# A change to a kernel

A Trainium2 kernel in raw Bass. Each change is traced through the code before it is run; then its result is given, and at the end why.

## The inputs

From the reference program:

~~~python
D_MODEL = 1024
BATCH = 1
SEQ = 1024
DEPTH = 1
DEC_BATCH = 1
DEC_SEQ = 2048
PAST_LEN = 128
D_MIX = D_MODEL
D_ATT = D_MIX // 2
D_POOL = D_MIX - D_ATT
N_HEADS = 8
QK_NOPE = 64
QK_ROPE = 32
V_DIM = D_ATT // N_HEADS
Q_LORA = 384
KV_LORA = 256
ROPE_THETA = 10000.0
Q_BLOCK = 128
POOL_WINDOWS = (2, 4, 8, 16)
N_POOL_GROUPS = len(POOL_WINDOWS)
POOL_GROUP = D_POOL // N_POOL_GROUPS
N_EXPERTS = 16
CAPACITY_FACTOR = 2
EXPERT_FF = 1024
D_IN = Q_LORA + KV_LORA + QK_ROPE + D_POOL
N_MOD = 6
EPS = 1e-6
kernel_name = "hymba_mla_pool_ec_moe_adaln_encoder"
_drawn_inputs = setup_inputs
def setup_inputs(seed: int = 0) -> dict:
    key = jax.random.key(seed)
    ks = jax.random.split(key, 20)
    f32 = jnp.float32
    L = DEPTH
    def nrm(k, shape, scale):
        return jax.random.normal(k, shape, f32) * scale
    mod_offset = jnp.array([0.0, 0.0, 1.0, 0.0, 0.0, 1.0], f32)[None, :, None]
    b_ada = (nrm(ks[5], (L, N_MOD, D_MODEL), 0.02) + mod_offset).reshape(L, N_MOD * D_MODEL)
    return {
        "x_prompt": nrm(ks[0], (BATCH, SEQ, D_MODEL), 1.0),
        "x_sample": nrm(ks[1], (DEC_BATCH, DEC_SEQ, D_MODEL), 1.0),
        "c_prompt": nrm(ks[2], (BATCH, D_MODEL), 1.0),
        "c_sample": nrm(ks[3], (DEC_BATCH, D_MODEL), 1.0),
        "w_ada": nrm(ks[4], (L, D_MODEL, N_MOD * D_MODEL), 0.1 * D_MODEL ** -0.5),
        "b_ada": b_ada,
        "w_in": nrm(ks[6], (L, D_MODEL, D_IN), D_MODEL ** -0.5),
        "q_norm_g": 1.0 + nrm(ks[7], (L, Q_LORA), 0.02),
        "kv_norm_g": 1.0 + nrm(ks[8], (L, KV_LORA), 0.02),
        "w_uq": nrm(ks[9], (L, Q_LORA, N_HEADS * (QK_NOPE + QK_ROPE)), Q_LORA ** -0.5),
        "w_ukv": nrm(ks[10], (L, KV_LORA, N_HEADS * (QK_NOPE + V_DIM)), KV_LORA ** -0.5),
        "w_pool": nrm(ks[11], (L, N_POOL_GROUPS, POOL_GROUP, POOL_GROUP), POOL_GROUP ** -0.5),
        "pool_scale": 1.0 + nrm(ks[12], (L, D_POOL), 0.1),
        "w_out": nrm(ks[13], (L, D_MIX, D_MODEL), D_MIX ** -0.5),
        "w_router": nrm(ks[14], (L, D_MODEL, N_EXPERTS), D_MODEL ** -0.5),
        "w_gate": nrm(ks[15], (L, N_EXPERTS, D_MODEL, EXPERT_FF), D_MODEL ** -0.5),
        "w_up": nrm(ks[16], (L, N_EXPERTS, D_MODEL, EXPERT_FF), D_MODEL ** -0.5),
        "w_down": nrm(ks[17], (L, N_EXPERTS, EXPERT_FF, D_MODEL), EXPERT_FF ** -0.5),
        "final_norm_g": 1.0 + nrm(ks[18], (D_MODEL,), 0.02),
    }
def setup_inputs(seed=0):
    import zlib
    import numpy as np
    out = dict(_drawn_inputs(seed))
    spreads = {}
    factors = {'q_norm_g': 8.0, 'kv_norm_g': 8.0, 'final_norm_g': 8.386, 'pool_scale': 5.114}
    for name, (base, spread) in spreads.items():
        noise = np.random.default_rng([zlib.crc32(name.encode()), seed]).standard_normal(out[name].shape)
        drawn = base * np.exp(spread * noise) if base else spread * noise
        out[name] = __import__('jax').numpy.asarray(drawn.astype(out[name].dtype))
    for name, factor in factors.items():
        out[name] = (out[name] * factor).astype(out[name].dtype)
    return out
~~~

## The kernel

This version passes the check below. Parts that the changes do not touch are left out, as marked.

~~~python
from contextlib import ExitStack
import numpy as np
import concourse.bass as bass
from concourse import mybir
F32 = mybir.dt.float32
F32R = mybir.dt.float32r
BF16 = mybir.dt.bfloat16
I32 = mybir.dt.int32
ALU = mybir.AluOpType
ACT = mybir.ActivationFunctionType
AX = mybir.AxisListType.X
P = 128
BANK = 512
D = 1024
KD = D // P
SEQS = (1024, 2048)
STARTS = (0, 1024)
TOKENS = sum(SEQS)
TILES = TOKENS // P
TILE0 = (0, SEQS[0] // P)
QL, KVL, ROPE, DP = 384, 256, 32, 512
D_IN = QL + KVL + ROPE + DP
HEADS, NOPE, VD = 8, 64, 64
QK = NOPE + ROPE
KQ, KKV = QL // P, KVL // P
KC = KQ + KKV
E = 16
FF = 1024
KF = FF // P
CAPS = tuple(2 * s // E for s in SEQS)
CT = tuple(c // P for c in CAPS)
EPS = 1e-6
WINDOWS = (2, 4, 8, 16)
QUADS, QUAD = 4, 32
def sequence(sem, start=0):
# ... lines 36 to 42 left out
    before, used = [], []
    def __init__(self, nc, ctx, stage):
        self.nc, self.ctx, self.stage = nc, ctx, stage
        Pools.before, Pools.used = Pools.used, []
    def sb(self, name, shape, dt=F32):
        return self.ctx.enter_context(self.nc.sbuf_tensor(f"{self.stage}_{name}", shape, dt))
    def ps(self, name, shape=(P, BANK), dt=F32):
        return self.ctx.enter_context(self.nc.psum_tensor(f"{self.stage}_{name}", list(shape), dt))
    def sem(self, name):
        s = self.ctx.enter_context(self.nc.semaphore(f"{self.stage}_{name}"))
        Pools.used.append(s.num)
        return s
    def clear_last(self, pool):
        nums = sorted(Pools.before)
        while nums:
            n = 1
            while n < len(nums) and nums[n] == nums[0] + n:
                n += 1
            pool.sem_clear(range(nums[0], nums[0] + n))
            nums = nums[n:]
# ... lines 63 to 71 left out
        bias = m.sb("bias", [2, 6 * D])
        rows = m.sb("rows", [2, 6 * D])
# ... lines 74 to 81 left out
        turned = m.sem("turned")
        cols_done = m.sem("cols_done")
        gates_stored = m.sem("gates_stored")
        block = ctx.enter_context(nc.Block())
        w_ada = w["w_ada"][0].rearrange("(p k) n -> p k n", k=KD)
        @block.sync
        def _(sp):
            for g, name in enumerate(("c_prompt", "c_sample")):
                sp.dma_start(ct[:, g, :], w[name][0].rearrange("(p k) -> p k", k=KD)).then_inc(small_in, 16)
            for n in range(NCH):
                if n == 1:
                    sp.dma_start(bias[:, :], w["b_ada"][0].partition_broadcast(2)).then_inc(bias_in, 16)
                    sp.dma_start(keep["ident"][:, :], w["k_ident"]).then_inc(bias_in, 16)
                if n >= RING:
                    sp.wait_ge(chunk_done, n - RING + 1)
                sp.dma_start(wa[:, n % RING], w_ada[:, :, n * BANK:(n + 1) * BANK]).then_inc(w_in[n % RING], 16)
            sp.wait_ge(rows_done, NCH)
            for a, part in enumerate((2, 5)):
                for g in range(2):
                    at = (2 * a + g) * D
                    sp.dma_start(w["s_gates"][0:1, at:at + D],
                                 rows[g:g + 1, part * D:(part + 1) * D]).then_inc(gates_stored, 16)
            sp.wait_ge(gates_stored, 64)
        @block.gpsimd
        def _(pool):
            m.clear_last(pool)
        @block.scalar
        def _(act):
            act.wait_ge(small_in, 32)
            nc.scalar.activation(cs[:], ct[:], ACT.Silu).then_inc(silu_done, 1)
        @block.tensor
        def _(pe):
            pe.wait_ge(silu_done, 1)
            for n in range(NCH):
                pe.wait_ge(w_in[n % RING], 16 * (n // RING + 1))
                if n >= 2:
                    pe.wait_ge(rows_done, n - 1)
                for k in range(KD):
                    mm = nc.tensor.matmul(r_ps[n % 2][0:2, :], cs[:, :, k], wa[:, n % RING, k, :],
                                          start=(k == 0), stop=(k == KD - 1))
                mm.then_inc(chunk_done, 1)
            pe.wait_ge(bias_in, 32)
            pe.wait_ge(rows_done, NCH)
            for i, j in enumerate(COLS):
                half = i // (2 * KD)
                c = 2 * (i % (2 * KD))
                mm = nc.tensor.transpose(c_ps[half][:, c:c + 2], rows[:, j * P:(j + 1) * P], keep["ident"][0:2, 0:2])
                mm.then_inc(turned, 1)
        @block.vector
        def _(dve):
            dve.wait_ge(bias_in, 32)
            for n in range(NCH):
                dve.wait_ge(chunk_done, n + 1)
                part = slice(n * BANK, (n + 1) * BANK)
                nc.vector.tensor_tensor(rows[:, part], r_ps[n % 2][0:2, :], bias[:, part], ALU.add).then_inc(rows_done, 1)
            for half, first in enumerate((0, 3 * KD)):
                dve.wait_ge(turned, 2 * KD * (half + 1))
                for g in range(2):
                    cols = c_ps[half][:, 0:4 * KD].rearrange("p (k g) -> p g k", g=2)[:, g, :]
                    nc.vector.tensor_copy(keep["modc"][:, g, first:first + KD], cols[:, 0:KD]).then_inc(cols_done, 1)
                    nc.vector.tensor_scalar(keep["modc"][:, g, first + KD:first + 2 * KD], cols[:, KD:2 * KD], 1.0,
                                            None, ALU.add).then_inc(cols_done, 1)
def in_proj(nc, w, keep):
    TB = 2
    UG = DP // P // TB
    NB = TILES // TB
    T = TB * P
# ... lines 149 to 151 left out
        wh = m.sb("wh", [P, KD, D_IN], F32R)
        wl = m.sb("wl", [P, KD, D_IN], F32R)
# ... lines 154 to 157 left out
        hh = m.sb("hh", [P, 2, KD, T], F32R)
        hl = m.sb("hl", [P, 2, KD, T], F32R)
        rope = m.sb("rope", [P, TILES, 2, ROPE])
        ms = m.sb("ms", [P, NB, TB])
# ... lines 162 to 168 left out
        eps = m.sb("eps", [P, 1])
# ... lines 170 to 175 left out
        w_lo_done = m.sem("w_lo_done")
        x_loaded = [m.sem(f"x_loaded{i}") for i in range(2)]
        rope_loaded = m.sem("rope_loaded")
        eps_set = m.sem("eps_set")
# ... lines 180 to 186 left out
        h_lo_done = m.sem("h_lo_done")
# ... lines 188 to 200 left out
        block = ctx.enter_context(nc.Block())
# ... lines 202 to 238 left out
        def _(pool):
            m.clear_last(pool)
            for b in range(NB):
                pool.wait_ge(x_rstd, b + 1)
                for j in range(TB):
                    nc.gpsimd.tensor_scalar(x[:, b % 2, j, :], x[:, b % 2, j, :], ms[:, b, j:j + 1], None,
                                            ALU.mult).then_inc(x_normed, 1)
# ... lines 246 to 382 left out
            def turn(b, c):
                i = KD // 2 * b + c
                if c == 0:
                    pe.wait_ge(x_normed, TB * (b + 1))
                if i >= 2:
                    pe.wait_ge(h_full, 2 * (i - 1))
                for a in range(2):
                    k = 2 * c + a
                    for j in range(TB):
                        mm = nc.tensor.transpose(t_ps[c % 2][:, (a * TB + j) * P:(a * TB + j + 1) * P],
                                                 x[:, b % 2, j, k * P:(k + 1) * P], keep["ident"][:, :])
                mm.then_inc(xt_ready, 1)
# ... lines 395 to 438 left out
def latent_proj(nc, w, keep):
    TB = BANK // P
    NB = TILES // TB
    QT, KT, VT = 8, HEADS // 2, TB
    NQ = HEADS // 2
    RT = HEADS * ROPE // P
    BANKS = 8
    SLOTS = NQ + RT + KT + VT
# ... lines 447 to 458 left out
    with ExitStack() as ctx:
# ... lines 460 to 462 left out
        gain = m.sb("gain", [P, KC])
# ... lines 464 to 478 left out
        gain_in = m.sem("gain_in")
# ... lines 480 to 484 left out
        w_lo_done = m.sem("w_lo_done")
# ... lines 486 to 492 left out
        stored = [m.sem(f"stored{i}") for i in range(SLOTS)]
# ... lines 494 to 499 left out
        block = ctx.enter_context(nc.Block())
# ... lines 501 to 680 left out
        def _(act):
# ... lines 682 to 685 left out
            for b in range(NB):
                rope = 0
                for n, (kind, i) in enumerate(ORDER):
# ... lines 689 to 703 left out
                    if kind == "v":
                        hi = out[:, slot].rearrange("p l n -> p (l n)").rearrange("p (h x) -> p h x", h=HEADS)[:, :, 0:VD]
                        src = ps[q % BANKS][:, :].rearrange("p (h x) -> p h x", h=HEADS)
                    else:
                        hi, src = out[:, slot, 0, :], ps[q % BANKS][:, :]
                    nc.scalar.activation(hi, src, ACT.Copy).then_inc(hi_done, 1)
        @block.vector
        def _(dve):
# ... lines 712 to 716 left out
            for b in range(NB):
# ... lines 718 to 720 left out
                for n, (kind, i) in enumerate(ORDER):
                    q = b * PER + n
                    slot = SLOT.get(kind, 0) + i
                    src = ps[q % BANKS][:, :]
# ... lines 725 to 744 left out
                    if kind == "v":
                        both = out[:, slot].rearrange("p l n -> p (l n)").rearrange("p (h x) -> p h x", h=HEADS)
                        hi, lo = both[:, :, 0:VD], both[:, :, VD:]
                        src = src.rearrange("p (h x) -> p h x", h=HEADS)
# ... lines 749 to 751 left out
def attention(nc, w, keep, g):
    S = SEQS[g]
    NT = S // P
# ... lines 755 to 768 left out
    with ExitStack() as ctx:
# ... lines 770 to 815 left out
        block = ctx.enter_context(nc.Block())
# ... lines 817 to 836 left out
        def _(sp):
# ... lines 838 to 841 left out
            def load_v(n, i):
                src = w["s_v"][t0:t0 + NT, :, bass.ds(n * 2 * VD, 2 * VD)]
                sp.dma_start(v[:, i].bitcast(F32), src.rearrange("t p c -> p t c")).then_inc(v_in[i], 16)
            def store(it, b):
                h, j = b // NQB % HU, b % NQB
                sp.wait_ge(att_done, it * NG + b + 1)
                sp.dma_start(w["s_att"][bass.ds((it * HU + b // NQB) * VD, VD),
                                        STARTS[g] + j * BANK:STARTS[g] + (j + 1) * BANK],
                             att[:, b % 2, :]).then_inc(att_stored[b % 2], 16)
# ... lines 851 to 1090 left out
def output_weights(nc, w, keep):
    KA = HEADS * VD // P
    with ExitStack() as ctx:
# ... lines 1094 to 1096 left out
        scale = m.sb("scale", [P, len(WINDOWS)])
# ... lines 1098 to 1105 left out
        w_lo_done = m.sem("w_lo_done")
        f_hi_done = m.sem("f_hi_done")
        f_lo_done = m.sem("f_lo_done")
        turned = m.sem("turned")
        turned_copied = m.sem("turned_copied")
        folded = m.sem("folded")
        block = ctx.enter_context(nc.Block())
        @block.sync
        def _(sp):
            sp.dma_start(wp[:], w["w_pool"][0].rearrange("g c d -> c g d")).then_inc(tabs_in, 16)
            sp.dma_start(scale[:, :], w["pool_scale"][0].rearrange("(g p) -> p g", p=P),
                         allow_slow_non_contiguous=True).then_inc(tabs_in, 16)
            for k in (*range(KA, KD), *range(KA)):
                sp.dma_start(wraw[:, k], w["w_out"][0][k * P:(k + 1) * P, :]).then_inc(w_in[k], 16)
        @block.gpsimd
        def _(pool):
            m.clear_last(pool)
            pool.wait_ge(tabs_in, 32)
            for g in range(KA):
                pool.wait_ge(w_in[KA + g], 16)
                if g >= 2:
                    pool.wait_ge(folded, g - 1)
                nc.gpsimd.tensor_scalar(scaled[:, g % 2], wraw[:, KA + g], scale[:, g:g + 1], None, ALU.mult).then_inc(w_scaled, 1)
        @block.tensor
        def _(pe):
            pe.wait_ge(tabs_in, 32)
            for g in range(KA):
                mm = nc.tensor.transpose(t_ps[:, g * P:(g + 1) * P], wp[:, g, :], keep["ident"][:, :])
            mm.then_inc(turned, 1)
            pe.wait_ge(turned_copied, 1)
            for g in range(KA):
                pe.wait_ge(w_scaled, g + 1)
                if g >= 2:
                    pe.wait_ge(f_lo_done, g - 1)
                for c in range(2):
                    mm = nc.tensor.matmul(y_ps[g % 2][:, c, :], wpt[:, g, :], scaled[:, g % 2, c * BANK:(c + 1) * BANK],
                                          start=True, stop=True)
                mm.then_inc(folded, 1)
        @block.scalar
        def _(act):
            def w_high(k):
                act.wait_ge(w_in[k], 16)
                nc.scalar.activation(keep["wo_h"][:, k, :], wraw[:, k, :], ACT.Copy).then_inc(w_hi_done, 1)
            act.wait_ge(turned, 1)
            nc.scalar.activation(wpt[:].rearrange("p g c -> p (g c)"), t_ps[:, :], ACT.Copy).then_inc(turned_copied, 1)
            for g in range(KA):
                act.wait_ge(folded, g + 1)
                nc.scalar.activation(keep["wo_h"][:, KA + g, :], y_ps[g % 2][:].rearrange("p c n -> p (c n)"),
                                     ACT.Copy).then_inc(f_hi_done, 1)
                w_high(g)
        @block.vector
        def _(dve):
            for g in range(KA):
                dve.wait_ge(f_hi_done, g + 1)
                nc.vector.tensor_tensor(keep["wo_l"][:, KA + g, :], y_ps[g % 2][:].rearrange("p c n -> p (c n)"),
                                        keep["wo_h"][:, KA + g, :].bitcast(F32), ALU.subtract).then_inc(f_lo_done, 1)
                dve.wait_ge(w_hi_done, g + 1)
                nc.vector.tensor_tensor(keep["wo_l"][:, g, :], wraw[:, g, :], keep["wo_h"][:, g, :].bitcast(F32),
                                        ALU.subtract).then_inc(w_lo_done, 1)
def out_proj(nc, w, keep):
    BLOCKS = TILES // 2
    SPLIT = TILE0[1] // 2
    KA = HEADS * VD // P
    with ExitStack() as ctx:
        m = Pools(nc, ctx, "outp")
        wh, wl = keep["wo_h"], keep["wo_l"]
# ... lines 1172 to 1182 left out
        ms = m.sb("ms", [P, 2])
        eps = m.sb("eps", [P, 1])
# ... lines 1185 to 1188 left out
        eps_set = m.sem("eps_set")
        tabs_in = m.sem("tabs_in")
        mix_in = [m.sem(f"mix_in{i}") for i in range(2)]
        x_in = [m.sem(f"x_in{i}") for i in range(2)]
# ... lines 1193 to 1199 left out
        squared = m.sem("squared")
        std_done = m.sem("std_done")
        rstd_done = m.sem("rstd_done")
# ... lines 1203 to 1210 left out
        block = ctx.enter_context(nc.Block())
# ... lines 1212 to 1221 left out
        def _(sp):
# ... lines 1223 to 1226 left out
            def body(r, g, before, last=False):
# ... lines 1228 to 1239 left out
                for u in range(2):
                    if before is not None:
                        sp.wait_ge(x1_done, 2 * r - (1 - u))
                    src = w[("x_prompt", "x_sample")[g]][0]
# ... lines 1244 to 1246 left out
        def _(pool):
            m.clear_last(pool)
            def scale(r, u):
# ... lines 1250 to 1312 left out
        def _(act):
# ... lines 1314 to 1318 left out
            def modulate(r, g):
# ... lines 1320 to 1322 left out
                for k in range(KD):
# ... lines 1324 to 1326 left out
                    nc.scalar.activation(h2[:, k, :], x_ps[:, k // 2 % 2, k % 2 * 2 * P:(k % 2 + 1) * 2 * P],
                                         ACT.Identity, bias=keep["modc"][:, g, 3 * KD + k:3 * KD + k + 1],
                                         scale=keep["modc"][:, g, 4 * KD + k:4 * KD + k + 1]).then_inc(h2_done, 1)
            def body(r, g, before, last=False):
# ... lines 1331 to 1333 left out
                for u in range(2):
# ... lines 1335 to 1338 left out
                    nc.scalar.activation(junk[:, u, :], x1[:, u, :], ACT.Square, scale=float(D) ** -0.5,
                                         accum_out=ms[:, u:u + 1]).then_inc(squared, 1)
# ... lines 1341 to 1354 left out
        def _(dve):
# ... lines 1356 to 1359 left out
            def body(r, g, before, last=False):
# ... lines 1361 to 1375 left out
                for u in range(2):
# ... lines 1377 to 1379 left out
                    nc.vector.tensor_scalar(xn[:, u, :], x1[:, u, :], ms[:, u:u + 1], None,
                                            ALU.mult).then_inc(xn_done, 1)
# ... lines 1382 to 1387 left out
            nc.vector.memset(eps[:], EPS).then_inc(eps_set, 1)
# ... lines 1389 to 1408 left out
        mm = nc.tensor.matmul(out, keep["hot"][:, e % 2, t, :], val, start=(t in (0, NP)), stop=(t in (NP - 1, TILES - 1)))
# ... lines 1410 to 1414 left out
    yield nc.vector.tensor_tensor(keep["gate"][:, e0:e1], got[:, :, :, 0], got[:, :, :, 4], ALU.add)
def selection(nc, w, keep):
    ROUNDS = 15
    WAYS = 4
    PIECES = 4
# ... lines 1420 to 1422 left out
    SLOTS = sum(CT)
# ... lines 1424 to 1426 left out
    with ExitStack() as ctx:
# ... lines 1428 to 1452 left out
        raw, wh, wl = (keep[name] for name in ("raw", "wh", "wl"))
# ... lines 1454 to 1462 left out
        w_lo_done = m.sem("w_lo_done")
        turned = m.sem("turned")
# ... lines 1465 to 1472 left out
        block = ctx.enter_context(nc.Block())
        @block.gpsimd
        def _(pool):
            m.clear_last(pool)
            for i in range(PIECES):
                part = slice(i * KD // PIECES, (i + 1) * KD // PIECES)
                pool.wait_ge(w_hi_done, i + 1)
                nc.gpsimd.tensor_tensor(wl[:, 0, part, :], raw[:, 0, part, :], wh[:, 0, part, :].bitcast(F32),
                                        ALU.subtract).then_inc(w_lo_done, 1)
            pool.wait_ge(w_lo_done, PIECES)
        @block.sync
        def _(sp):
            sp.dma_start(quads[:, :], w["k_quads"]).then_inc(quads_in, 16)
            for dst, src in ((one[:, :], w["k_one"]), (two[:, :], w["k_two"]), (below[:, :], w["k_below"]),
                             (iota[:, :], w["k_iota"][0:P].partition_broadcast(P)),
                             (first[:].rearrange("p e t -> p (e t)"), w["k_first"].partition_broadcast(P)),
                             (ids[:].rearrange("p t v -> p (t v)"), w["k_ids"])):
                sp.dma_start(dst, src).then_inc(tabs_in, 16)
            for c in range(2):
                for i, name in enumerate(("w_gate", "w_up")):
                    src = w[name][0][0, :, c * 256:(c + 1) * 256].rearrange("(k p) n -> p k n", p=P)
                    sp.dma_start(raw[:, c, :, i * 256:(i + 1) * 256], src).then_inc(raw_in[c], 16)
            for c in range(2):
                sp.wait_ge(raw_in[c], 32)
# ... lines 1497 to 1499 left out
        def _(dve):
# ... lines 1501 to 1503 left out
            dve.wait_ge(turned, 1)
# ... lines 1505 to 1576 left out
            for e in range(LISTS_FIRST):
                dve.wait_ge(moved, e + 1)
                nc.vector.tensor_copy(got[:, e].rearrange("p s v -> p (s v)"), g_ps[e][:, 0:SLOTS * V]).then_inc(got_done, 1)
# ... lines 1580 to 1583 left out
        def _(act):
            act.wait_ge(step_done, 3)
            nc.scalar.activation(aff[:], aff[:], ACT.Exp).then_inc(exp_done, 1)
            act.wait_ge(raw_in[0], 32)
            for i in range(PIECES):
                part = slice(i * KD // PIECES, (i + 1) * KD // PIECES)
                nc.scalar.activation(wh[:, 0, part, :], raw[:, 0, part, :], ACT.Copy).then_inc(w_hi_done, 1)
        @block.tensor
        def _(pe):
# ... lines 1593 to 1596 left out
            mm.then_inc(turned, 1)
# ... lines 1598 to 1620 left out
                list_products(nc, keep, g_ps[e], e).then_inc(moved, 1)
def experts(nc, w, keep):
    CHUNKS = 6
    GU = 4
    PIECES = 4
    SLOTS = sum(CT)
# ... lines 1627 to 1632 stand in the diff
        raw, wh, wl = (keep[name] for name in ("raw", "wh", "wl"))
        rows = m.sb("rows", [P, SLOTS, D])
        xf = m.sb("xf", [P, 2, C])
        xh = m.sb("xh", [P, KD, C], F32R)
        xl = m.sb("xl", [P, KD, C], F32R)
        silu = m.sb("silu", [P, 2, C])
        hf = m.sb("hf", [P, 2, C])
        hh = m.sb("hh", [P, KF, C], F32R)
        hl = m.sb("hl", [P, KF, C], F32R)
        ye = m.sb("ye", [P, SLOTS, D])
# ... lines 1643 to 1648 stand in the diff
        d_ps = [m.ps(f"d_ps{i}") for i in range(2)]
        g2_in = m.sem("g2_in")
        raw_in = [m.sem(f"raw_in{i}") for i in range(2)]
        w_hi_done = m.sem("w_hi_done")
        w_lo_done = m.sem("w_lo_done")
        gather_index = m.sem("gather_index")
        add_index = m.sem("add_index")
        gathered = [m.sem(f"gathered{i}") for i in range(SLOTS)]
        pool_waited = m.sem("pool_waited")
        sp_waited = m.sem("sp_waited")
        turned = m.sem("turned")
# ... lines 1660 to 1665 left out
        h_hi_done = m.sem("h_hi_done")
        h_lo_done = m.sem("h_lo_done")
        d_ready = m.sem("d_ready")
        ye_done = m.sem("ye_done")
        hot_done = m.sem("hot_done")
        moved = m.sem("moved")
# ... lines 1672 to 1677 stand in the diff
            body(0, False)
            with eng.Fori(1, E - 1) as e:
                body(e, False)
# ... lines 1681 to 1686 stand in the diff
        def _(sp):
            def load(e, c):
                s = c % 2
                if c < GU:
                    for i, name in enumerate(("w_gate", "w_up")):
                        src = w[name][0][bass.ds(e, 1), :, c * 256:(c + 1) * 256]
                        sp.dma_start(raw[:, s, :, i * 256:(i + 1) * 256],
                                     src.rearrange("o (k p) n -> p (o k) n", p=P)).then_inc(raw_in[s], 16)
                else:
                    src = w["w_down"][0][bass.ds(e, 1), :, (c - GU) * BANK:(c - GU + 1) * BANK]
                    src = src.rearrange("o (k p) n -> p (o k) n", p=P)
                    for i in range(2):
                        half = slice(i * KD // 2, (i + 1) * KD // 2)
                        sp.dma_start(raw[:, s, half, :], src[:, half, :]).then_inc(raw_in[s], 16)
            def body(e, last):
                after = e + 1
                for c in range(CHUNKS - 1 if last else CHUNKS):
                    if is_first(e) and c == 0:
                        continue
                    if c >= 2 or not is_first(e):
                        sp.wait_ge(w_lo_done, (e * CHUNKS + c - 1) * PIECES)
                        sp.sem_inc(sp_waited, 1)
                    else:
                        sp.wait_ge(turned, 1)
                    load(*((e, c + 1) if c + 1 < CHUNKS else (after, 0)))
            sp.wait_ge(turned, 1)
            for g in range(2):
# ... lines 1714 to 1719 stand in the diff
            def gather(e):
                nc.gpsimd.tensor_copy(to_gather[:, :].unsqueeze(1), keep["index"][:, bass.ds(e, 1), :]).then_inc(gather_index, 1)
                pool.wait_ge(gather_index, e + 1)
                pool.sem_inc(pool_waited, 1)
                for s in range(SLOTS):
                    pool.indirect_dma_start(out=rows[:, s, :], out_offset=None, in_=w["s_xn"],
                                            in_offset=bass.IndirectOffsetOnAxis(ap=to_gather[:, s:s + 1], axis=0)
                                            ).then_inc(gathered[s], 16)
            def body(e, last):
                if not last:
                    pool.wait_ge(turned, (e + 1) * KD)
                    for s in range(SLOTS):
                        pool.wait_ge(gathered[s], (e + 1) * 16)
                    gather(e + 1)
                for s in range(SLOTS):
# ... lines 1735 to 1744 stand in the diff
            gather(0)
            over_experts(pool, body)
            for s in range(SLOTS):
                pool.wait_ge(added[s], E * 16)
        @block.tensor
        def _(pe):
            def turn(e, k):
                if k == 0:
                    for s in range(SLOTS):
                        pe.wait_ge(gathered[s], (e + 1) * 16)
                if not (isinstance(e, int) and e == 0 and k < 2):
                    pe.wait_ge(x_full, (e * KD + k - 1) * 2)
                for s in range(SLOTS):
                    mm = nc.tensor.transpose(t_ps[k % 2][:, s * P:(s + 1) * P], rows[:, s, k * P:(k + 1) * P],
                                             keep["ident"][:, :])
                mm.then_inc(turned, 1)
            def body(e, last):
                for c in range(GU):
                    if c or not is_first(e):
                        pe.wait_ge(w_lo_done, (e * CHUNKS + c) * PIECES)
                    for i in range(2):
# ... lines 1766 to 1768 left out
                        if c > 0:
                            pe.wait_ge(h_full, e * KF + f - 1)
                        for ps, col in ((a_ps, i * P), (u_ps, 256 + i * P)):
                            for k in range(KD):
                                hi, lo = wh[:, c % 2, k, col:col + P], wl[:, c % 2, k, col:col + P]
# ... lines 1774 to 1777 left out
                        mm.then_inc(gu_ready, 1)
                        if is_first(e) and f >= 1:
                            for n in LIST_SLOTS[f - 1]:
                                pe.wait_ge(hot_done, n + 1)
                                if n >= 2:
                                    pe.wait_ge(got_done, n - 1)
# ... lines 1784 to 1808 stand in the diff
        def chunk_is_used(eng, e, c):
            if c < GU:
                eng.wait_ge(gu_ready, e * KF + 2 * (c + 1))
            else:
                eng.wait_ge(d_ready, e * DOWNS + (c - GU + 1) * SLOTS)
        @block.scalar
        def _(act):
            def split(e, c):
                s = c % 2
                if c >= 2 or not is_first(e):
                    act.wait_ge(raw_in[s], (e * (CHUNKS // 2) + c // 2) * 32)
                for i in range(PIECES):
                    part = slice(i * KP, (i + 1) * KP)
                    nc.scalar.activation(wh[:, s, part, :], raw[:, s, part, :], ACT.Copy).then_inc(w_hi_done, 1)
            def modulate(e, k):
                act.wait_ge(turned, e * KD + k + 1)
                if not (isinstance(e, int) and e == 0 and k < 2):
                    act.wait_ge(x_lo_done, e * KD + k - 1)
                for g, cols in enumerate((slice(0, NP), slice(NP, C))):
                    nc.scalar.activation(xf[:, k % 2, cols], t_ps[k % 2][:, cols], ACT.Identity,
                                         bias=keep["modc"][:, g, 3 * KD + k:3 * KD + k + 1],
                                         scale=keep["modc"][:, g, 4 * KD + k:4 * KD + k + 1]).then_inc(x_full, 1)
                if not is_first(e):
                    act.wait_ge(x_full, (e * KD + k + 1) * 2)
                    nc.scalar.activation(xh[:, k, :], xf[:, k % 2, :], ACT.Copy).then_inc(x_hi_done, 1)
            def body(e, last):
                for c in range(CHUNKS):
                    nxt = (e, c + 1) if c + 1 < CHUNKS else (e + 1, 0)
                    if c + 1 < CHUNKS or not last:
                        if c >= 1:
                            chunk_is_used(act, e, c - 1)
                        elif not is_first(e):
                            act.wait_ge(d_ready, e * DOWNS)
                        split(*nxt)
                    if c < GU:
                        for i in range(2):
                            f = 2 * c + i
                            act.wait_ge(gu_ready, e * KF + f + 1)
                            nc.scalar.activation(silu[:, i, :], a_ps[i][:, 0:C], ACT.Silu).then_inc(silu_done, 1)
                            act.wait_ge(h_full, e * KF + f + 1)
                            nc.scalar.activation(hh[:, f, :], hf[:, i, :], ACT.Copy).then_inc(h_hi_done, 1)
                    elif not last:
# ... lines 1851 to 1859 stand in the diff
                s = c % 2
                for i in range(PIECES):
                    part = slice(i * KP, (i + 1) * KP)
                    dve.wait_ge(w_hi_done, (e * CHUNKS + c - 1) * PIECES + i + 1)
                    nc.vector.tensor_tensor(wl[:, s, part, :], raw[:, s, part, :], wh[:, s, part, :].bitcast(F32),
                                            ALU.subtract).then_inc(w_lo_done, 1)
            def x_low(e, k):
                if is_first(e):
                    dve.wait_ge(x_full, 2 * (k + 1))
                    nc.vector.tensor_copy(xh[:, k, :], xf[:, k % 2, :]).then_inc(x_hi_done, 1)
                dve.wait_ge(x_hi_done, e * KD + k + 1)
                nc.vector.tensor_tensor(xl[:, k, :], xf[:, k % 2, :], xh[:, k, :].bitcast(F32),
                                        ALU.subtract).then_inc(x_lo_done, 1)
            def lists(f):
                if f < KF - 1:
# ... lines 1875 to 1878 left out
                if f >= 1:
                    for n in LIST_SLOTS[f - 1]:
                        dve.wait_ge(moved, n + 1)
                        nc.vector.tensor_copy(keep["got"][:, LISTS_FIRST + n].rearrange("p s v -> p (s v)"),
                                              t_ps[n % 2][:, 0:SLOTS * LIST_V]).then_inc(got_done, 1)
                if f == KF - 1:
# ... lines 1885 to 1888 left out
            def body(e, last):
                for c in range(CHUNKS):
                    if c + 1 < CHUNKS or not last:
                        split(*((e, c + 1) if c + 1 < CHUNKS else (e + 1, 0)))
                    if c < GU:
                        for i in range(2):
                            f = 2 * c + i
                            dve.wait_ge(silu_done, e * KF + f + 1)
                            nc.vector.tensor_tensor(hf[:, i, :], u_ps[i][:, 0:C], silu[:, i, :],
                                                    ALU.mult).then_inc(h_full, 1)
                            dve.wait_ge(h_hi_done, e * KF + f + 1)
                            nc.vector.tensor_tensor(hl[:, f, :], hf[:, i, :], hh[:, f, :].bitcast(F32),
# ... lines 1901 to 1989 stand in the diff
        keep[name] = ctx.enter_context(nc.sbuf_tensor(f"keep_{name}", shape, dt, side=side))
    with ExitStack() as ctx:
        moe_ctx = ctx.enter_context(ExitStack())
        tile(ctx, "ident", [P, P])
        tile(ctx, "modc", [P, 2, 6 * KD])
        tile(ctx, "index", [P, E, sum(CT)], I32)
        tile(ctx, "gate", [P, E, sum(CT)])
# ... lines 1997 to 2001 left out
        with ExitStack() as route_ctx:
            tile(route_ctx, "logits", [P, TOKENS])
            with ExitStack() as out_ctx:
                tile(out_ctx, "wo_h", [P, KD, D], F32R)
                tile(out_ctx, "wo_l", [P, KD, D], F32R)
                output_weights(nc, w, keep)
                out_proj(nc, w, keep)
            tile(moe_ctx, "raw", [P, 2, KD, BANK], side="right")
            tile(moe_ctx, "wh", [P, 2, KD, BANK], F32R, side="right")
            tile(moe_ctx, "wl", [P, 2, KD, BANK], F32R, side="right")
            tile(moe_ctx, "vals1", [P, TILE0[1], E, LIST_V], BF16, side="right")
            tile(moe_ctx, "vals2", [P, TILES - TILE0[1], E, 2, LIST_V], BF16, side="right")
            tile(moe_ctx, "place", [P, E, TILES, 2], BF16, side="right")
            tile(moe_ctx, "iota", [P, P], BF16, side="right")
            tile(moe_ctx, "hot", [P, 2, TILES, P], BF16, side="right")
# ... lines 2017 to 2024 stand in the diff
    "s_kr": [2, ROPE, TOKENS],
    "s_qn": [2, HEADS, NOPE, TOKENS],
    "s_qr": [2, HEADS, ROPE, TOKENS],
    "s_kn": [2, HEADS, NOPE, TOKENS],
    "s_v": [TILES, P, HEADS * 2 * VD],
# ... lines 2030 to 2033 left out
    "s_x": [TOKENS, D],
    "s_xn": [TOKENS, D],
}
def constants():
# ... lines 2038 to 2040 left out
    for g in range(2):
        ang = np.arange(SEQS[g], dtype=np.float32)[:, None] * inv[None, :]
        for a, f in enumerate((np.cos, np.sin)):
            t = f(ang).astype(np.float32).reshape(-1, P, ROPE // 2)
            rope[TILE0[g]:TILE0[g] + SEQS[g] // P, :, a] = np.concatenate([t, t], -1)
    out["k_rope"] = rope
    turned = rope[TILE0[1]:].reshape(SEQS[1], 2, ROPE).transpose(1, 2, 0).copy()
    turned[1, :ROPE // 2] *= -1
    out["k_rope_t"] = np.ascontiguousarray(turned.reshape(2 * ROPE, SEQS[1]))
# ... lines 2050 to 2087 left out
~~~

## The check

Each version is built for the chip and then run in the instruction-level simulator with its race detector on. The run must end, and the outputs must be finite and agree with the reference within bounds. A version can fail by a data race, a semaphore race, a deadlock, NaN or inf, wrong values, a read of memory that it has not written, or a refusal by the build. The simulator fills memory that was never written with NaN and refuses most reads of bytes that still belong to an earlier tile.

## Change 1, to the kernel above

~~~diff
--- before.py
+++ after.py
@@ -1627,6 +1627,9 @@
     C = SLOTS * P
     NP = CT[0] * P
     KP = KD // PIECES
+    R = 4
+    BLOCKS = TILES // 2
+    EARLY_BLOCKS = TILE0[1] // 2
     TURNS = ((0, 1), (2,), (3,), (4,), (5, 6), (7,))
     with ExitStack() as ctx:
         m = Pools(nc, ctx, "moe")
@@ -1643,6 +1646,10 @@
         g2 = m.sb("g2", [P, 2, D])
         to_gather = m.sb("to_gather", [P, SLOTS], I32)
         to_add = m.sb("to_add", [P, SLOTS], I32)
+        fin = raw[:].rearrange("p s k n -> p (s k n)").rearrange("p (r j d) -> p r j d", r=R, j=2)
+        gain = rows[:, 0, :]
+        ms = m.sb("ms", [P, TILES])
+        eps = m.sb("eps", [P, 1])
         a_ps = [m.ps(f"a_ps{i}") for i in range(2)]
         u_ps = [m.ps(f"u_ps{i}") for i in range(2)]
         t_ps = [m.ps(f"t_ps{i}") for i in range(2)]
@@ -1672,6 +1679,14 @@
         got_done = m.sem("got_done")
         listed = m.sem("listed")
         added = [m.sem(f"added{i}") for i in range(SLOTS)]
+        gain_in = m.sem("gain_in")
+        eps_set = m.sem("eps_set")
+        fin_in = [m.sem(f"fin_in{i}") for i in range(R)]
+        squared = m.sem("squared")
+        std_done = m.sem("std_done")
+        rstd_done = m.sem("rstd_done")
+        y_done = m.sem("y_done")
+        y_stored = [m.sem(f"y_stored{i}") for i in range(R)]
         block = ctx.enter_context(nc.Block())
         DOWNS = 2 * SLOTS
         def over_experts(eng, body):
@@ -1681,6 +1696,8 @@
             body(E - 1, True)
         LATER = E - LISTS_FIRST
         LIST_SLOTS = [range(f * LATER // (KF - 1), (f + 1) * LATER // (KF - 1)) for f in range(KF - 1)]
+        def down(last, j):
+            return (j // 2, j % 2) if last else (j % SLOTS, j // SLOTS)
         def is_first(e):
             return isinstance(e, int) and e == 0
         @block.sync
@@ -1714,6 +1731,19 @@
                 at = (2 + g) * D
                 sp.dma_start(g2[:, g, :], w["s_gates"][0, at:at + D].partition_broadcast(P)).then_inc(g2_in, 16)
             over_experts(sp, body)
+            sp.wait_ge(turned, E * KD)
+            sp.dma_start(gain, w["final_norm_g"].partition_broadcast(P)).then_inc(gain_in, 16)
+            sp.wait_ge(w_lo_done, E * CHUNKS * PIECES)
+            for b in range(BLOCKS):
+                if b == 0:
+                    sp.wait_ge(added[0], 16 * E)
+                if b == EARLY_BLOCKS:
+                    for s in range(1, SLOTS):
+                        sp.wait_ge(added[s], 16 * E)
+                if b >= R:
+                    sp.wait_ge(y_stored[b % R], 16 * (b // R))
+                src = w["s_x"][b * 2 * P:(b + 1) * 2 * P, :].rearrange("(j p) d -> p j d", p=P)
+                sp.dma_start(fin[:, b % R], src).then_inc(fin_in[b % R], 16)
         @block.gpsimd
         def _(pool):
             m.clear_last(pool)
@@ -1735,10 +1765,13 @@
                     if not is_first(e):
                         pool.wait_ge(added[s], e * 16)
                 nc.gpsimd.tensor_copy(to_add[:, :].unsqueeze(1), keep["index"][:, bass.ds(e, 1), :]).then_inc(add_index, 1)
-                pool.wait_ge(ye_done, (e + 1) * DOWNS)
+                if not last:
+                    pool.wait_ge(ye_done, (e + 1) * DOWNS)
                 pool.wait_ge(add_index, e + 1)
                 pool.sem_inc(pool_waited, 1)
                 for s in range(SLOTS):
+                    if last:
+                        pool.wait_ge(ye_done, e * DOWNS + 2 * (s + 1))
                     pool.indirect_dma_start(out=w["s_x"],
                                             out_offset=bass.IndirectOffsetOnAxis(ap=to_add[:, s:s + 1], axis=0),
                                             in_=ye[:, s, :], in_offset=None, compute_op=ALU.add).then_inc(added[s], 16)
@@ -1784,25 +1817,25 @@
                                 list_products(nc, keep, t_ps[n % 2], LISTS_FIRST + n).then_inc(moved, 1)
                 if is_first(e):
                     pe.wait_ge(got_done, LATER)
-                for n in range(2):
+                for j in range(DOWNS):
+                    s, n = down(last, j)
                     c = GU + n
-                    pe.wait_ge(w_lo_done, (e * CHUNKS + c) * PIECES)
-                    for s in range(SLOTS):
-                        j = n * SLOTS + s
-                        if not last:
-                            for k in TURNS[j]:
-                                turn(e + 1, k)
-                        if j >= 2:
-                            pe.wait_ge(ye_done, e * DOWNS + j - 1)
-                        out = d_ps[j % 2][:, :]
-                        for k in range(KF):
-                            if j == 0:
-                                pe.wait_ge(h_lo_done, e * KF + k + 1)
-                            h_hi, h_lo = hh[:, k, s * P:(s + 1) * P], hl[:, k, s * P:(s + 1) * P]
-                            nc.tensor.matmul(out, h_hi, wh[:, c % 2, k, :], start=(k == 0), stop=False)
-                            nc.tensor.matmul(out, h_hi, wl[:, c % 2, k, :], start=False, stop=False)
-                            mm = nc.tensor.matmul(out, h_lo, wh[:, c % 2, k, :], start=False, stop=(k == KF - 1))
-                        mm.then_inc(d_ready, 1)
+                    if s == 0:
+                        pe.wait_ge(w_lo_done, (e * CHUNKS + c) * PIECES)
+                    if not last:
+                        for k in TURNS[j]:
+                            turn(e + 1, k)
+                    if j >= 2:
+                        pe.wait_ge(ye_done, e * DOWNS + j - 1)
+                    out = d_ps[j % 2][:, :]
+                    for k in range(KF):
+                        if j == 0:
+                            pe.wait_ge(h_lo_done, e * KF + k + 1)
+                        h_hi, h_lo = hh[:, k, s * P:(s + 1) * P], hl[:, k, s * P:(s + 1) * P]
+                        nc.tensor.matmul(out, h_hi, wh[:, c % 2, k, :], start=(k == 0), stop=False)
+                        nc.tensor.matmul(out, h_hi, wl[:, c % 2, k, :], start=False, stop=False)
+                        mm = nc.tensor.matmul(out, h_lo, wh[:, c % 2, k, :], start=False, stop=(k == KF - 1))
+                    mm.then_inc(d_ready, 1)
             for k in range(KD):
                 turn(0, k)
             over_experts(pe, body)
@@ -1851,9 +1884,31 @@
                         for j in range((c - GU) * SLOTS, (c - GU + 1) * SLOTS):
                             for k in TURNS[j]:
                                 modulate(e + 1, k)
+            def store(b):
+                act.wait_ge(y_done, 2 * b + 2)
+                g = int(2 * b >= TILE0[1])
+                row = b * 2 * P - STARTS[g]
+                dst = w[("y_prompt", "y_sample")[g]][0][row:row + 2 * P, :].rearrange("(j p) d -> p j d", p=P)
+                act.dma_start(dst, fin[:, b % R]).then_inc(y_stored[b % R], 16)
             for k in range(KD):
                 modulate(0, k)
             over_experts(act, body)
+            act.wait_ge(eps_set, 1)
+            for b in range(BLOCKS):
+                act.wait_ge(fin_in[b % R], 16 * (b // R + 1))
+                for j in range(2):
+                    if 2 * b + j >= 2:
+                        act.wait_ge(squared, 2 * b + j - 1)
+                    nc.scalar.activation(rows[:, 1 + j, :], fin[:, b % R, j, :], ACT.Square, scale=float(D) ** -0.5,
+                                         accum_out=ms[:, 2 * b + j:2 * b + j + 1]).then_inc(squared, 1)
+                act.wait_ge(squared, 2 * b + 2)
+                nc.scalar.activation(ms[:, 2 * b:2 * b + 2], ms[:, 2 * b:2 * b + 2], ACT.Sqrt,
+                                     bias=eps[:, 0:1]).then_inc(std_done, 1)
+                if b >= 1:
+                    store(b - 1)
+            store(BLOCKS - 1)
+            for i in range(R):
+                act.wait_ge(y_stored[i], 16 * (BLOCKS // R))
         @block.vector
         def _(dve):
             def split(e, c):
@@ -1901,89 +1956,41 @@
                                                     ALU.subtract).then_inc(h_lo_done, 1)
                             if is_first(e):
                                 lists(f)
-                    else:
-                        for s in range(SLOTS):
-                            n = c - GU
-                            j = n * SLOTS + s
-                            if not last:
-                                for k in TURNS[j]:
-                                    x_low(e + 1, k)
-                            if n == 0 and not is_first(e):
-                                dve.wait_ge(added[s], e * 16)
-                            dve.wait_ge(d_ready, e * DOWNS + j + 1)
-                            nc.vector.scalar_tensor_tensor(ye[:, s, n * BANK:(n + 1) * BANK], d_ps[j % 2][:, :],
-                                                           keep["gate"][:, bass.ds(e, 1), s:s + 1].rearrange("p o s -> p (o s)"),
-                                                           g2[:, int(s >= CT[0]), n * BANK:(n + 1) * BANK],
-                                                           ALU.mult, ALU.mult).then_inc(ye_done, 1)
+                    elif not last:
+                        for j in range((c - GU) * SLOTS, (c - GU + 1) * SLOTS):
+                            for k in TURNS[j]:
+                                x_low(e + 1, k)
+                            weigh(e, last, j)
+                if last:
+                    for j in range(DOWNS):
+                        weigh(e, last, j)
+                        if j >= 2:
+                            normalise(j - 2)
+            def weigh(e, last, j):
+                s, n = down(last, j)
+                if n == 0 and not is_first(e):
+                    dve.wait_ge(added[s], e * 16)
+                dve.wait_ge(d_ready, e * DOWNS + j + 1)
+                nc.vector.scalar_tensor_tensor(ye[:, s, n * BANK:(n + 1) * BANK], d_ps[j % 2][:, :],
+                                               keep["gate"][:, bass.ds(e, 1), s:s + 1].rearrange("p o s -> p (o s)"),
+                                               g2[:, int(s >= CT[0]), n * BANK:(n + 1) * BANK],
+                                               ALU.mult, ALU.mult).then_inc(ye_done, 1)
+            def normalise(b):
+                if b == 0:
+                    dve.wait_ge(gain_in, 16)
+                dve.wait_ge(std_done, b + 1)
+                nc.vector.reciprocal(ms[:, 2 * b:2 * b + 2], ms[:, 2 * b:2 * b + 2]).then_inc(rstd_done, 1)
+                dve.wait_ge(rstd_done, b + 1)
+                for j in range(2):
+                    nc.vector.scalar_tensor_tensor(fin[:, b % R, j, :], fin[:, b % R, j, :], ms[:, 2 * b + j:2 * b + j + 1],
+                                                   gain, ALU.mult, ALU.mult).then_inc(y_done, 1)
+            nc.vector.memset(eps[:], EPS).then_inc(eps_set, 1)
             for k in range(KD):
                 x_low(0, k)
             dve.wait_ge(g2_in, 32)
             over_experts(dve, body)
-def final_norm(nc, w, keep):
-    with ExitStack() as ctx:
-        m = Pools(nc, ctx, "fin")
-        R = 4
-        BLOCKS = TILES // 2
-        gain = m.sb("gain", [P, D])
-        x = m.sb("x", [P, R, 2, D])
-        y = m.sb("y", [P, R, 2, D])
-        ms = m.sb("ms", [P, TILES])
-        eps = m.sb("eps", [P, 1])
-        gain_in = m.sem("gain_in")
-        eps_set = m.sem("eps_set")
-        x_in = [m.sem(f"x_in{i}") for i in range(R)]
-        squared = m.sem("squared")
-        std_done = m.sem("std_done")
-        rstd_done = m.sem("rstd_done")
-        y_done = m.sem("y_done")
-        stored = [m.sem(f"stored{i}") for i in range(R)]
-        block = ctx.enter_context(nc.Block())
-        @block.gpsimd
-        def _(pool):
-            m.clear_last(pool)
-        @block.sync
-        def _(sp):
-            sp.dma_start(gain[:, :], w["final_norm_g"].partition_broadcast(P)).then_inc(gain_in, 16)
-            for b in range(BLOCKS):
-                if b >= R:
-                    sp.wait_ge(y_done, 2 * (b - R + 1))
-                src = w["s_x"][b * 2 * P:(b + 1) * 2 * P, :].rearrange("(j p) d -> p j d", p=P)
-                sp.dma_start(x[:, b % R], src).then_inc(x_in[b % R], 16)
-        def store(act, b):
-            act.wait_ge(y_done, 2 * b + 2)
-            g = int(2 * b >= TILE0[1])
-            row = b * 2 * P - STARTS[g]
-            dst = w[("y_prompt", "y_sample")[g]][0][row:row + 2 * P, :].rearrange("(j p) d -> p j d", p=P)
-            act.dma_start(dst, y[:, b % R]).then_inc(stored[b % R], 16)
-        @block.scalar
-        def _(act):
-            act.wait_ge(eps_set, 1)
-            for b in range(BLOCKS):
-                act.wait_ge(x_in[b % R], 16 * (b // R + 1))
-                if b >= R:
-                    act.wait_ge(stored[b % R], 16 * (b // R))
-                for j in range(2):
-                    nc.scalar.activation(y[:, b % R, j, :], x[:, b % R, j, :], ACT.Square, scale=float(D) ** -0.5,
-                                         accum_out=ms[:, 2 * b + j:2 * b + j + 1]).then_inc(squared, 1)
-                act.wait_ge(squared, 2 * b + 2)
-                nc.scalar.activation(ms[:, 2 * b:2 * b + 2], ms[:, 2 * b:2 * b + 2], ACT.Sqrt,
-                                     bias=eps[:, 0:1]).then_inc(std_done, 1)
-                if b >= 1:
-                    store(act, b - 1)
-            store(act, BLOCKS - 1)
-            for i in range(R):
-                act.wait_ge(stored[i], 16 * (BLOCKS // R))
-        @block.vector
-        def _(dve):
-            nc.vector.memset(eps[:], EPS).then_inc(eps_set, 1)
-            dve.wait_ge(gain_in, 16)
-            for b in range(BLOCKS):
-                dve.wait_ge(std_done, b + 1)
-                nc.vector.reciprocal(ms[:, 2 * b:2 * b + 2], ms[:, 2 * b:2 * b + 2]).then_inc(rstd_done, 1)
-                dve.wait_ge(rstd_done, b + 1)
-                for j in range(2):
-                    nc.vector.scalar_tensor_tensor(y[:, b % R, j, :], x[:, b % R, j, :], ms[:, 2 * b + j:2 * b + j + 1],
-                                                   gain[:, :], ALU.mult, ALU.mult).then_inc(y_done, 1)
+            for b in range(DOWNS - 2, BLOCKS):
+                normalise(b)
 def build(nc, w):
     keep = {}
     def tile(ctx, name, shape, dt=F32, side=None):
@@ -2017,8 +2024,6 @@
             tile(moe_ctx, "got", [P, E, sum(CT), LIST_V], side="right")
             selection(nc, w, keep)
         experts(nc, w, keep)
-        moe_ctx.close()
-        final_norm(nc, w, keep)
 SCRATCH = {
     "s_gates": [1, 4 * D],
     "s_ct": [TILES, P, 2 * KC * P],
~~~

### Trace

1. Hunks in order.
- Constants: `R = 4`, `BLOCKS = 12` (TILES = 24), `EARLY_BLOCKS = 4` (TILE0[1] = 8).
- Views: `fin` over `raw`, `gain = rows[:, 0, :]`; new tiles `ms`, `eps`.
- New semaphores: `gain_in`, `eps_set`, `fin_in[4]`, `squared`, `std_done`, `rstd_done`, `y_done`, `y_stored[4]`.
- `down(last, j)`: order of (s, n).
- SP: gain load, twelve loads of `s_x` into `fin`.
- Pool: per-slot `ye_done` waits for the last expert.
- PE: down loop rewritten over j, banks `d_ps[j % 2]`.
- ACT: `store`, Square into `rows[:, 1 + j]`, Sqrt on `ms`.
- DVE: `weigh`, `normalise`, memset of `eps`; `final_norm` removed.
- `build`: `moe_ctx.close()` and the `final_norm` call removed.

2. Sizes. CAPS = (128, 256), CT = (1, 2), SLOTS = 3, DOWNS = 6. `raw` holds 2·8·512 = 8192 floats per partition and `fin` needs 4·2·1024 = 8192, an exact fit. `fin[:, 0:2]` is raw slot 0, `fin[:, 2:4]` raw slot 1. `rows[:, 1]` and `rows[:, 2]` exist with three slots. SBUF grows by about 100 bytes per partition. Fourteen semaphores are added; the stage's full count is in lines left out. `moe_ctx` was entered on `ctx`, so it still closes.

3. PE order. For non-last experts `down` gives (j % 3, j // 3), the former order, with `s == 0` at j = 0 and 3. For e = 15: (0,0), (0,1), (1,0), (1,1), (2,0), (2,1). The `w_lo_done` waits fall at j = 0 (94·4 = 376) and j = 1 (95·4 = 380). Chunk 0 of expert 0 is split in `selection`, so this stage's total is (96 − 1)·4 = 380: both are reachable. Is `wh` slot 1 overwritten under the interleaving? `split` of chunk 5 follows `chunk_is_used(act, e, 3)`, and `c + 1 < CHUNKS or not last` suppresses any later split. Both slots stay intact.

4. Pool. For e = 15 the waits are `ye_done >= 90 + 2(s + 1)`: 92, 94, 96. With the new order slot s is complete after j = 2s + 1, that is at 92, 94, 96, and the increments come from DVE alone. The counts match.

5. Gain load. `sp.wait_ge(turned, E * KD)` asks for 128. `turn(0, k)` gives 8 and experts 0 to 14 give 15·8 = 120, so 128 is the total. At that value all PE reads of `rows` are complete, and those turns waited for `gathered[s] >= 256`. The gain write and the Square writes into `rows` follow, the latter through `fin_in`.

6. The new wait on `w_lo_done`. The line is `sp.wait_ge(w_lo_done, E * CHUNKS * PIECES)` = 16·6·4 = 384. Can 384 be reached? The `experts` semaphore `w_lo_done` is incremented by DVE's `split`, four times per call. The calls sit under `if c + 1 < CHUNKS or not last`.
- Expert 0: c = 0..5 call split(0,1) … split(0,5), split(1,0): 24.
- Expert 7: six calls, running total 8·24 = 192.
- Experts 0 to 14: 15·24 = 360.
- Expert 15: c = 0..4 only, split(15,1) … split(15,5): 20, total 380.

7. The constant is checked against the passing code. DVE's own wait is `(e * CHUNKS + c - 1) * PIECES + i + 1`; for split(0,1), i = 0, this is 1, so counting starts at chunk 1. For split(15,5), i = 3, it is 94·4 + 4 = 380. PE's wait `(e * CHUNKS + c) * PIECES` means chunk c is complete, and for the last chunk it is 380. SP's wait at e = 0, c = 2 is `(0 + 2 − 1)·4 = 4`, the end of split(0,1), before raw slot 1 is reloaded. All three agree that the semaphore starts at 0. The four increments for chunk 0, made by Pool's `tensor_tensor` in `selection`, go to `selection`'s own `w_lo_done = m.sem("w_lo_done")`, a separate allocation. The count ends at 380, four short of 384. SP never passes this line, on any schedule.

8. Consequences. SP issues the gain load and then stops; no load into `fin` is issued and `fin_in[0]` stays 0. ACT finishes its expert loop, passes `eps_set >= 1`, and blocks on `act.wait_ge(fin_in[0], 16)`, so `std_done` stays 0. DVE in the last body runs weigh j = 0, 1, 2, then `normalise(0)`: `gain_in >= 16` passes, `std_done >= 1` does not. `ye_done` stops at 93. PE at j = 4 needs `ye_done >= 90 + 3 = 93` and passes; at j = 5 it needs 94 and blocks. Pool issues slot 0 at 92 and blocks at 94 for slot 1. All five engines are stuck.

9. Does anything fail earlier? The removed Pool wait `ye_done >= (e + 1) * DOWNS` goes only for the last expert and is replaced by step 4's waits. The `to_add` copy keeps its `added[s] >= e * 16` waits and `add_index`. DVE's `weigh` keeps `added[s] >= e * 16` at n == 0, which in the new order precedes n == 1 of the same slot. PSUM: PE writes `d_ps[j % 2]` after `ye_done >= e * DOWNS + j − 1`, the read of j − 2; DVE reads after `d_ready >= e * DOWNS + j + 1`. `weigh` and `normalise` are defined before `over_experts(dve, body)` calls them. The memset of `eps` touches a tile that its DVE neighbours do not use. No earlier fault appears in these lines.

10. Places beyond the blocked line, briefly. Blocks 0 to 3 are rows 0 to 1023 and wait for `added[0] >= 256`; slot 0 is the prompt's slot, though the extent that the detector assigns to an indirect write into `s_x` is something the Trainium skill does not say. Block 4 needs `added[1..2] >= 256` and `y_stored[0] >= 16`; `store(0)` follows Sqrt of block 1 and `y_done >= 2`, given by `normalise(0)`. `normalise(3)` follows weigh j = 5, and the tail covers blocks 4 to 11. The Square into `rows[:, 1 + j]` waits for `squared >= 2b + j − 1`, the previous writer of that row. None of this is reached, since every `fin` load lies behind the wait for 384.

11. Weighing. The wait for 384 on a semaphore whose total is 380 is unsatisfiable on every schedule, and steps 3 to 5 and 9 show no fault ahead of it. A possible report on `s_x` lies after that wait and ranks below it. The forecast is a deadlock: SP held at `w_lo_done >= 384` with the value at 380, and ACT, DVE, PE and Pool held behind it.

Verdict before the run: it deadlocks (chance of passing: 2 in 100).

### Result

The version deadlocked.

~~~text
DeadlockException: Deadlock detected!
simulate(): machine quiescent with 53 timeline(s) still parked — deadlock:
  core 0 I-24902: parked on SemWait { wait: SyncWait { sync_type: semaphore, id: 168, ant_name: Some("moe_w_lo_done"), wait_mode: sem_ge_imm, wait_value: Some(384), wait_reg: None }, receive_overhead_ns: 0 }
  core 0 I-25045: parked on SemWait { wait: SyncWait { sync_type: semaphore, id: 150, ant_name: Some("moe_ye_done"), wait_mode: sem_ge_imm, wait_value: Some(94), wait_reg: None }, receive_overhead_ns: 8 }
  core 0 I-27243: parked on SemWait { wait: SyncWait { sync_type: semaphore, id: 150, ant_name: Some("moe_ye_done"), wait_mode: sem_ge_imm, wait_value: Some(94), wait_reg: None }, receive_overhead_ns: 29 }
~~~

## Trying a fix

Step 6 found this fault. The parked wait on `moe_w_lo_done` for 384 is SP's new line, against a total of 380; the two waits on `moe_ye_done` for 94 are the PE and Pool waits that step 8 puts behind it. Only the constant is wrong.

~~~diff
--- before.py
+++ after.py
@@ -1734,5 +1734,5 @@
             sp.wait_ge(turned, E * KD)
             sp.dma_start(gain, w["final_norm_g"].partition_broadcast(P)).then_inc(gain_in, 16)
-            sp.wait_ge(w_lo_done, E * CHUNKS * PIECES)
+            sp.wait_ge(w_lo_done, (E * CHUNKS - 1) * PIECES)
             for b in range(BLOCKS):
                 if b == 0:
~~~

The wait now asks for (96 - 1) * 4 = 380, which DVE gives in `split(15, 5)` before its first `weigh` of expert 15, and which still follows every read of `raw`. The tail then runs for the first time. Its chain of waits closes on paper. The main risk is a race report on `s_x`: blocks 0 to 3 are read while the adds of slots 1 and 2 may be in flight. Chance of passing: 72 in 100.

The patched version passed the check.

The run confirms 380 as a reachable count and that the tail ends with outputs within bounds; the feared race on `s_x` was not reported. The patch cures the fault and gives up nothing of the change. `turned` at `E * KD` is exact, and no other printed wait needs mending. The patched version was not run on a chip, and the passing run does not settle how the slot adds are ordered against the loads there.

## Why change 1 failed

A wait for at least a count can end only if that count is supplied. By the code, chunk c of expert e is complete at `(e * CHUNKS + c) * PIECES`, so the last chunk stands at (15·6 + 5)·4 = 380. Before the change no wait in these lines asked for more, and the final norm ran as a separate stage with its own `x` and `y`, so it wrote nothing over `raw` and needed no wait on `w_lo_done`. A chip would hang too (not run): the code never supplies 384.

The trace in hindsight. Step 6 decided it, and step 8 foresaw the values in the message. One sentence of step 7 is false: "All three agree that the semaphore starts at 0" counts DVE's wait among the waits on `w_lo_done`, but that line is `dve.wait_ge(w_hi_done, ...)`, a different semaphore. Only PE's and SP's waits are on `w_lo_done`, and they support the total of 380 without it. Step 2 left the semaphore count to left-out lines; the build accepted it. Step 10's doubt about the extent of the indirect write into `s_x` concerns lines that the patched version keeps unchanged; the checker raised nothing there, which settles nothing about the chip.

To carry over. When a later stage is folded into a loop's tail and waits for a semaphore's final value, count the increments that this stage's own semaphore receives, leaving out first items done by an earlier stage and calls skipped on the last trip. Compare the total with the highest existing wait on the same semaphore.
